# A change to a kernel

A Trainium2 kernel in Tile. Each change is traced through the code before it is run; then its result is given, and at the end why.

## The inputs

From the reference program:

~~~python
D_MODEL = 1024
BATCH = 1
SEQ = 512
DEPTH = 2
CHUNK = 64
N_A_LAYERS = DEPTH // 2
N_B_LAYERS = DEPTH - N_A_LAYERS
A_HEADS = 8
A_KEY_DIM = 128
A_VAL_DIM = D_MODEL // A_HEADS
A_FORGET_DIM = A_HEADS * A_KEY_DIM
A_IN_DIM = 2 * A_FORGET_DIM + 2 * D_MODEL
B_HEADS = 16
B_HEAD_DIM = D_MODEL // B_HEADS
B_DIM = B_HEADS * B_HEAD_DIM
B_PAST_CHUNKS = 8
B_BAND = (B_PAST_CHUNKS + 1) * CHUNK
REL_CLIP = 256
N_REL = REL_CLIP + CHUNK
FFN_DIM = -(-8 * D_MODEL // (3 * 256)) * 256
NORM_EPS = 1e-6
N_MOD = 6
MASK_VALUE = -1e30
MIN_FORGET = 1e-30
kernel_name = "yoco_hgrn2_chunk_band_attention_trunk"
_drawn_inputs = setup_inputs
def setup_inputs(seed: int = 0) -> dict:
    key = jax.random.key(seed)
    ks = jax.random.split(key, 24)
    f32 = jnp.float32
    nrm = lambda k, shape, s: jax.random.normal(k, shape, f32) * s
    D = D_MODEL
    return {
        "x": nrm(ks[0], (BATCH, SEQ, D), 1.0),
        "c": nrm(ks[1], (BATCH, D), 1.0),
        "mod_w": nrm(ks[2], (DEPTH, D, N_MOD * D), 0.5 * D ** -0.5),
        "mod_b": nrm(ks[3], (DEPTH, N_MOD * D), 0.02),
        "norm_mix": 1.0 + nrm(ks[4], (DEPTH, D), 0.02),
        "norm_ffn": 1.0 + nrm(ks[5], (DEPTH, D), 0.02),
        "ffn_w_in": nrm(ks[6], (DEPTH, D, 2 * FFN_DIM), D ** -0.5),
        "ffn_w_out": nrm(ks[7], (DEPTH, FFN_DIM, D), FFN_DIM ** -0.5),
        "a_w_in": nrm(ks[8], (N_A_LAYERS, D, A_IN_DIM), D ** -0.5),
        "a_w_out": nrm(ks[9], (N_A_LAYERS, D, D), D ** -0.5),
        "a_lb": nrm(ks[10], (N_A_LAYERS, A_FORGET_DIM), 1.0),
        "a_out_norm": 1.0 + nrm(ks[11], (N_A_LAYERS, A_VAL_DIM), 0.02),
        "kv_norm": 1.0 + nrm(ks[12], (D,), 0.02),
        "kv_mod_w": nrm(ks[13], (D, 2 * D), 0.5 * D ** -0.5),
        "kv_mod_b": nrm(ks[14], (2 * D,), 0.02),
        "kv_w": nrm(ks[15], (D, 2 * B_DIM), D ** -0.5),
        "b_w_q": nrm(ks[16], (N_B_LAYERS, D, B_DIM), D ** -0.5),
        "b_w_o": nrm(ks[17], (N_B_LAYERS, B_DIM, D), B_DIM ** -0.5),
        "b_rel_bias": nrm(ks[18], (N_B_LAYERS, N_REL, B_HEADS), 0.5),
        "final_norm": 1.0 + nrm(ks[19], (D,), 0.02),
    }
def setup_inputs(seed=0):
    import zlib
    import numpy as np
    out = dict(_drawn_inputs(seed))
    spreads = {}
    factors = {'norm_mix': 8.0,
     'norm_ffn': 6.835,
     'a_out_norm': 8.0,
     'kv_norm': 8.0,
     'kv_mod_b': 8.0,
     'b_rel_bias': 2.705,
     'final_norm': 2.838}
    for name, (base, spread) in spreads.items():
        noise = np.random.default_rng([zlib.crc32(name.encode()), seed]).standard_normal(out[name].shape)
        drawn = base * np.exp(spread * noise) if base else spread * noise
        out[name] = __import__('jax').numpy.asarray(drawn.astype(out[name].dtype))
    for name, factor in factors.items():
        out[name] = (out[name] * factor).astype(out[name].dtype)
    return out
~~~

## The kernel

This version passes the check below. Parts that the changes do not touch are left out, as marked.

~~~python
from contextlib import ExitStack
import numpy as np
import concourse.bass as bass
import concourse.tile as tile
from concourse import mybir
from concourse._compat import with_exitstack
F32 = mybir.dt.float32
F32R = mybir.dt.float32r
U8 = mybir.dt.uint8
AF = mybir.ActivationFunctionType
ALU = mybir.AluOpType
P = 128
D = 1024
S = 512
KT = D // P
NB = S // P
FF = 2816
FT = FF // P
AH = 8
BH = 16
BD = 64
NREL = 320
EPS = 1e-6
NEG = -1e30
MIN_FORGET = 1e-30
C_C = 0
C_MB = 8
C_KVB = C_MB + 96
C_NM = C_KVB + 16
C_NF = C_NM + 16
C_KVN = C_NF + 16
C_FIN = C_KVN + 8
C_LB = C_FIN + 8
C_ON = C_LB + 8
NCOL = C_ON + 1
FAST = (0, 1)
PLAIN = 4
CUT, WRITE_AT = 256, 11
# ... lines 39 to 44 stand in the diff
GATES = {1: (), 2: (), 3: (0, 1), 4: (2, 3)}
@with_exitstack
def trunk(ctx: ExitStack, tc: tile.TileContext, d, out):
    nc = tc.nc
    T, A, V, G = nc.tensor, nc.scalar, nc.vector, nc.gpsimd
    cst = ctx.enter_context(tc.tile_pool(name="cst", bufs=1))
    wp = ctx.enter_context(tc.tile_pool(name="wp", bufs=3))
    sm = ctx.enter_context(tc.tile_pool(name="sm", bufs=3))
    pp = ctx.enter_context(tc.tile_pool(name="pp", bufs=8, space=bass.MemoryType.PSUM))
    def bank(name):
        return pp.tile([P, S], F32, tag="ps", name=name)
    cols = cst.tile([P, NCOL], F32, tag="cols", name="cols")
    nc.sync.dma_start(cols, d["cols"])
    ident = cst.tile([P, P], F32, tag="ident", name="ident")
    nc.sync.dma_start(ident, d["ident"])
    h = [cst.tile([P, S], F32, tag=f"h{j}", name=f"h{j}") for j in range(KT)]
    ones = cst.tile([P, P], F32, tag="ones", name="ones")
    V.memset(ones, 1.0)
    mean_col = cst.tile([P, 1], F32, tag="mean", name="mean")
    V.memset(mean_col, 1.0 / D)
    V.memset(sm.tile([P, 48], F32, tag="pad", name="pad", bufs=1), 0.0)
    eps = cst.tile([P, 1], F32, tag="eps", name="eps")
    V.memset(eps, EPS)
    nhalf = cst.tile([P, 8], F32, tag="nhalf", name="nhalf")
    V.memset(nhalf, -0.5)
    lb = cst.tile([P, AH], F32, tag="lb", name="lb")
    oml = cst.tile([P, AH], F32, tag="oml", name="oml")
    lbt = sm.tile([P, AH], F32, tag="lbt", name="lbt")
    V.tensor_sub(lbt, cols[:, C_LB:C_LB + AH], cols[:, C_LB:C_LB + AH])
    lbe = sm.tile([P, AH], F32, tag="lbe", name="lbe")
    A.activation(lbe, lbt, AF.Exp)
    lbr = sm.tile([P, AH], F32, tag="lbr", name="lbr")
    V.reciprocal(lbr, lbe)
    lbs = sm.tile([P, AH], F32, tag="lbs", name="lbs")
    V.tensor_mul(lbs, lbe, lbr)
    V.tensor_sub(lb, lbs, lbs)
    V.tensor_scalar(oml, lb, -1.0, 1.0, op0=ALU.mult, op1=ALU.add)
    cact = cst.tile([P, KT], F32, tag="cact", name="cact")
    csig = sm.tile([P, KT], F32, tag="csig", name="csig")
# ... lines 84 to 93 stand in the diff
            A.activation(wl, raw, AF.Copy, scale=-1.0)
            G.dma_start(out=wl, in_=raw, accum_op=ALU.add)
        else:
            low = V.tensor_sub(wl, raw, wh)
            if key[0] in ("av", "g", "zf", "q", "ao") or key[1] == "o":
                state["mods_after"] = low
# ... lines 100 to 106 stand in the diff
    def load(n):
        while state["loaded"] < min(n, len(plan)):
            key, src, nk, n_ = plan[state["loaded"]]
            nm = "_".join(str(x) for x in key)
            raws[key] = wp.tile([P, nk, n_], F32, tag="raw", name=f"r_{nm}")
            nc.sync.dma_start(raws[key], src)
            state["loaded"] += 1
    def fetch(i, ahead):
# ... lines 115 to 121 stand in the diff
            ready[key] = split(raw, nk, n, nm, "w", key)
            if key in shifts:
                sh = shifts[key]
                pa = sm.tile([P, S], F32, tag="et", name=f"wsh_{nm}", bufs=2)[:, 0:P]
                V.tensor_scalar_mul(pa, raw[:, 0, :], sh[:, 0:1])
                for kt in range(1, nk):
                    V.scalar_tensor_tensor(pa, raw[:, kt, :], sh[:, kt:kt + 1], pa, op0=ALU.mult, op1=ALU.add)
                partial[key] = pa
            state["split"] += 1
    def weight(key, ahead=SPLIT_AHEAD):
        assert plan[state["used"]][0] == key, (plan[state["used"]][0], key)
        fetch(state["used"], ahead)
        state["used"] += 1
        return ready.pop(key)
    def take(key):
        assert plan[state["used"]][0] == key, (plan[state["used"]][0], key)
        load(state["used"] + LOAD_AHEAD + 1)
        state["used"] += 1
        state["split"] = state["used"]
        return raws.pop(key)
    def mm3(ps, w, kt, u, start, stop):
        wh, wl = w
        uh, ul = u
        T.matmul(ps, wh[:, kt, :], uh, start=start, stop=False)
        T.matmul(ps, wh[:, kt, :], ul, start=False, stop=False)
        T.matmul(ps, wl[:, kt, :], uh, start=False, stop=stop)
    def proj(key, u, res, kts=range(KT)):
        w = weight(key)
        ps = bank("_".join(str(x) for x in key))
        for kt in range(KT):
            mm3(ps, w, kt, u[kt], kt == 0, kt == KT - 1)
            if kt == KT - 1:
                res.append(ps)
            yield
    def proj_tok(key, u, res):
        pss = [bank("_".join(str(x) for x in key) + f"_{b}") for b in range(NB)]
        for kp in range(KT // 2):
            wh, wl = weight(key + (kp,))
            for k2 in range(2):
                kt = 2 * kp + k2
                uh, ul = u[kt]
                for b in range(NB):
                    c = slice(b * P, (b + 1) * P)
                    T.matmul(pss[b], uh[:, c], wh[:, k2, :], start=kt == 0, stop=False)
                    T.matmul(pss[b], uh[:, c], wl[:, k2, :], start=False, stop=False)
                    T.matmul(pss[b], ul[:, c], wh[:, k2, :], start=False, stop=kt == KT - 1)
                    if kt == KT - 1 and b == NB - 1:
                        res += pss
                    yield
    def usplit(pool, tag, src, nm):
        uh = pool.tile([P, S], F32R, tag=tag + "h", name=nm + "h")
        ul = pool.tile([P, S], F32R, tag=tag + "l", name=nm + "l")
# ... lines 174 to 176 left out
    def square_into(acc, j, nm, c=slice(0, S)):
# ... lines 178 to 186 left out
    def mean_square(acc, nm, b0=0, b1=NB):
# ... lines 188 to 191 left out
    def rstd(pst, nm, b0=0, b1=NB):
# ... lines 193 to 198 left out
    def bcast(rs, nm, b0=0, b1=NB):
        n = b1 - b0
        dg = sm.tile([P, NB, P], F32, tag="ut", name=f"{nm}_dg{b0}", bufs=2)
# ... lines 202 to 206 left out
    def rstd_bcast(pst, nm, b0=0, b1=NB):
        return bcast(rstd(pst, nm, b0, b1), nm, b0, b1)
    def scaled(j, a, nm):
        uh = cst.tile([P, S], F32R, tag=f"uh{j}", name=f"{nm}h{j}", bufs=1)
        ul = cst.tile([P, S], F32R, tag=f"ul{j}", name=f"{nm}l{j}", bufs=1)
        state["scaled"] = A.activation(uh, h[j], AF.Identity, scale=a)
        V.scalar_tensor_tensor(ul, h[j], a, uh, op0=ALU.mult, op1=ALU.subtract)
        return uh, ul
    def early_pair(keys, us, acc, nm):
        ws = [weight(k) for k in keys]
        pss = [bank("e_" + "_".join(str(x) for x in k)) for k in keys]
# ... lines 218 to 234 left out
        for i, ps in enumerate(pss):
            t = sm.tile([P, S], F32, tag="et", name=f"{nm}_z{i}", bufs=2)
# ... lines 237 to 239 left out
    def modulated(pool, tag, j, rb, a, sh, nm):
        t = sm.tile([P, S], F32, tag="ut", name=f"{nm}_t{j}", bufs=2)
        V.scalar_tensor_tensor(t, h[j], a, rb, op0=ALU.mult, op1=ALU.mult)
        uh = pool.tile([P, S], F32R, tag=f"{tag}h{j}", name=f"{nm}h{j}", bufs=1)
        ul = pool.tile([P, S], F32R, tag=f"{tag}l{j}", name=f"{nm}l{j}", bufs=1)
# ... lines 245 to 247 left out
    def mod_vectors(names, extra=None):
        steps = [(vectors.index(v), j) for v in names for j in range(KT)]
        ahead = 2 if extra else 1
        rows, raw = {}, None
# ... lines 252 to 260 left out
        for n, (i, j) in enumerate(steps):
            load_row(n + ahead)
            if j == 0:
                raw = sm.tile([P, KT], F32, tag="mcol", name=f"mcol{i}", bufs=2)
# ... lines 265 to 271 left out
    def drain(gen):
        for _ in gen:
            pass
# ... lines 275 to 278 left out
    def residual(j, ps, g, c=slice(0, S)):
        V.scalar_tensor_tensor(h[j][:, c], ps[:, c], g[:, j:j + 1], h[j][:, c], op0=ALU.mult, op1=ALU.add)
    def fast_inputs(fp, rb, a, sh, nm):
        H = S // 2
        his = [fp.tile([P, 8, H], F32R, tag=f"uo{j}", name=f"{nm}_h{j}") for j in range(KT // 2)]
        los = [[cst.tile([P, 2, H], F32R, tag=f"u{'hl'[q % 2]}{2 * j + q // 2}", name=f"{nm}_l{j}_{q}", bufs=1)
                for q in range(4)] for j in range(KT // 2)]
# ... lines 286 to 288 left out
        sp = sh.rearrange("p (j e) -> p j e", e=2)
# ... lines 290 to 301 left out
        def sums(g, late):
# ... lines 303 to 314 left out
            for j in (2 * g, 2 * g + 1):
                v, u_ = y[:, 2:4, j % 2, :], his[j][:, 6:8, :]
                A.activation(u_, v, AF.Copy)
                V.tensor_sub(los[j][3], v, u_)
        return his, los, sums
    def ffn(layer, z0, u, g2, side, finish):
        nm = f"f{layer}"
        fast = layer in FAST
        with tc.tile_pool(name=nm, bufs=1) as fp:
            a = []
            raw_a = {}
            FIRST = FT - 16
            if fast:
                his, los, sums = fast_inputs(fp, *u, nm)
# ... lines 329 to 332 left out
            def activated(n):
                if not fast or n == FT - 1:
                    return sm.tile([P, S], F32, tag="sq", name=f"{nm}_at{n}", bufs=2)
                g, e = divmod(n, 2) if n < FIRST else divmod(n - FIRST, 4)
                if e == 0:
                    tag, m = (f"ab{g}", 2) if n < FIRST else (f"xs{g}", 4)
                    raw_a[n] = fp.tile([P, m, S], F32, tag=tag, name=f"{nm}_ar{n}")
                return raw_a[n - e][:, e, :]
            def kept(n, at):
                a.append(at if fast else usplit(fp, f"a{n}", at, f"{nm}_a{n}"))
            for n in range(PLAIN if fast else FT):
                sg = sm.tile([P, S], F32, tag="ut", name=f"{nm}_s{n}", bufs=2)
                at = activated(n)
                if n == 0:
                    (tg, bg), (tu, bu) = z0
                    A.activation(sg, tg, AF.Silu, bias=bg)
                    V.scalar_tensor_tensor(at, tu, bu, sg, op0=ALU.add, op1=ALU.mult)
                else:
                    res = []
                    drain(proj((nm, n, 0), u, res))
                    if not fast:
                        next(side, None)
                        next(side, None)
                    elif n in (2, 3):
                        sums(1, n == 3)
                    drain(proj((nm, n, 1), u, res))
                    if not fast:
                        next(side, None)
                    A.activation(sg, res[0], AF.Silu)
                    V.tensor_mul(at, res[1], sg)
                kept(n, at)
                if fast and n in (1, 2):
# ... lines 365 to 370 stand in the diff
            def parts(k):
                if isinstance(a[k], tuple):
                    return a[k]
                if not places:
                    tag, m = room.pop(0)
                    t = fp.tile([P, 2 * m, S], F32R, tag=tag, name=f"{nm}_p{k}")
                    places.extend((t[:, 2 * i, :], t[:, 2 * i + 1, :]) for i in range(m))
                ah, al = places.pop(0)
                A.activation(ah, a[k], AF.Copy)
                V.tensor_sub(al, a[k], ah)
                a[k] = ah, al
                return a[k]
            chunks = ((0, 8), (8, 8), (16, 6))
            if fast:
                pss = [bank(f"{nm}_o{n}_0") for n in range(2)]
                for ci, (k0, nk) in enumerate(chunks):
                    ws = [weight((nm, "o", n, ci)) for n in range(2)]
                    for kt in range(nk):
                        k = k0 + kt
                        if k + 1 < FT:
                            parts(k), parts(k + 1)
                        for w, ps in zip(ws, pss):
                            mm3(ps, w, kt, a[k], k == 0, k == FT - 1)
                    for _ in range(2):
                        next(side, None)
                for n, ps in enumerate(pss):
                    residual(n, ps, g2)
                    later = finish(n, slice(0, S))
            for n in range(2 if fast else 0, KT):
                ws = []
                cuts = (slice(0, S),) if n < KT - 1 or not layer else (slice(0, CUT), slice(CUT, S))
                for c in cuts:
                    ps = bank(f"{nm}_o{n}_{c.start}")
                    for ci, (k0, nk) in enumerate(chunks):
                        if c.start == 0:
                            ws.append(weight((nm, "o", n, ci)))
                        for kt in range(nk):
                            k = k0 + kt
                            if c.start and k in later:
                                later.pop(k)()
                            mm3(ps[:, c], ws[ci], kt, [x[:, c] for x in a[k]], k == 0, k == FT - 1)
                        for _ in range(1 + (fast and ci == 0)):
                            next(side, None)
                    residual(n, ps, g2, c)
                    later = finish(n, c)
            drain(side)
    def fast_tiles(fp, nm, slot, activated, kept, side):
        H = S // 2
        ops = {}
        def halves(key, raw, n_, at=NEAR):
            wh, wl = (wp.tile([P, SHIFT + D], F32R, tag="w" + x, name=f"{key}_{x}")[:, at:at + 4 * n_ * P]
                      .rearrange("p (i j c) -> p i j c", i=n_, j=4) for x in "hl")
# ... lines 423 to 425 left out
        def prepare(n):
            m = f"{nm}_{n}"
            c1 = take((nm, n, "c1")).rearrange("p (o j) c -> p o j c", o=2)
            c2 = take((nm, n, "c2")).rearrange("p (o j) c -> p o j c", o=2)
            x1 = fp.tile([P, 2, 4, P], F32, tag="x1", name=f"{m}_x1")
            x2 = fp.tile([P, 2, 4, P], F32, tag="x2", name=f"{m}_x2")
            b11, b21, b22, b12 = c1[:, 0], c1[:, 1], c2[:, 0], c2[:, 1]
            t2, t1, t3, t4 = x1[:, 0], x1[:, 1], x2[:, 0], x2[:, 1]
# ... lines 434 to 442 left out
            yield
            ops[n, 3], = halves(f"{m}_w4", c2[:, 0:1], 1, NEAR if (n - PLAIN) % EVERY else APART)
            yield
        def stream():
            for n in range(PLAIN, FT):
                yield from prepare(n)
        def product(n, i, ps, s, start, stop):
            wh, wl = ops.pop((n, i))
            for j in range(4):
                uh, ul = slot(j, s)
                f = start and j == 0
                T.matmul(ps, wh[:, j, :], uh, start=f, stop=False, skip_group_check=True)
                T.matmul(ps, wh[:, j, :], ul, start=False, stop=False, skip_group_check=True)
                T.matmul(ps, wl[:, j, :], uh, start=False, stop=stop and j == 3, skip_group_check=True)
        chunks = stream()
        done = {"n": 0}
        def ahead(upto):
            while done["n"] < upto and next(chunks, chunks) is not chunks:
                done["n"] += 1
        AHEAD = 2
        for i, n in enumerate(range(PLAIN, FT)):
            at = activated(n)
            r1, r2, r3 = (bank(f"{nm}_r{q}_{n}")[:, 0:H] for q in (1, 2, 3))
            pu = sm.tile([P, 2, H], F32, tag="ut", name=f"{nm}_pu{n}", bufs=2)
            qu = sm.tile([P, 2, H], F32, tag="et", name=f"{nm}_qu{n}", bufs=2)
            p1, u2, p5, u3 = pu[:, 0, :], pu[:, 1, :], qu[:, 0, :], qu[:, 1, :]
            row1, row2 = at[:, H:S], at[:, 0:H]
            ahead(4 * i + 1 + AHEAD)
            product(n, 1, r1, 1, True, True)
            A.activation(p1, r1, AF.Copy)
            product(n, 5, r2, 4, True, True)
            A.activation(p5, r2, AF.Copy)
            ahead(4 * i + 2 + AHEAD)
            product(n, 6, r1, 5, False, True)
            A.activation(u2, r1, AF.Copy)
            product(n, 2, r3, 3, True, True)
            V.tensor_add(p1, r3, p1)
            A.activation(p1, p1, AF.Silu)
            ahead(4 * i + 3 + AHEAD)
            product(n, 7, r1, 6, False, True)
            A.activation(u3, r1, AF.Copy)
            ahead(4 * i + 4 + AHEAD)
            product(n, 3, r2, 7, False, True)
            V.tensor_add(row2, u3, p5)
            V.tensor_add(row1, r2, u2)
            V.tensor_mul(row1, row1, p1)
            product(n, 4, r1, 2, False, True)
            A.activation(p5, r1, AF.Silu)
            last = V.tensor_mul(row2, row2, p5)
            kept(n, at)
            if i % 3:
                state["mods_after"] = last
# ... lines 495 to 500 stand in the diff
    mix = ctx.enter_context(ExitStack())
    hp = mix.enter_context(tc.tile_pool(name="hgrn", bufs=1))
    up = cst
    acc = sm.tile([P, S], F32, tag="nacc", name="acc0", bufs=1)
    first = [bank(f"first{i}") for i in range(6)]
    fraw, mrow, wfs, u, sqs, a1 = {}, {}, {}, {}, {}, []
    def load_mod(j, v):
        if v and j in (0, 2):
            t = hp.tile([P, 3, D], F32, tag="kq", name=f"mrow{v}_{j}", bufs=2)
            for i, k in enumerate((j, 4 + j, 5 + j)):
                mrow[k, 1] = t[:, i, :]
        elif v and j < 4:
            mrow[j, v] = hp.tile([P, D], F32, tag="f", name=f"mrow{v}_{j}", bufs=2)
        elif not v and j in (4, 5):
            if j == 4:
                t = hp.tile([P, NB, D], F32, tag="vt", name="mrow0_4")
                mrow[4, 0], mrow[5, 0] = t[:, 0, :], t[:, 1, :]
        elif not v:
            pool, tag = ((hp, "mraw2"), (mp, "mraw"))[j in (2, 3)]
            mrow[j, v] = pool.tile([P, D], F32, tag=tag, name=f"mrow{v}_{j}", bufs=2)
# ... lines 521 to 525 left out
    def mod_entry(j, v):
        raw = sm.tile([P, 1], F32, tag=f"m{v}", name=f"m{v}_{j}", bufs=4)
        mw = mrow.pop((j, v))
        V.scalar_tensor_tensor(mw, mw, 1.0, crow, op0=ALU.mult, op1=ALU.mult, accum_out=raw)
        r = sm.tile([P, 1], F32, tag=f"a{v}", name=f"a{v}_{j}", bufs=KT)
        if v:
            A.activation(r, raw, AF.Identity, scale=cols[:, C_NM + j:C_NM + j + 1], bias=gb[:, j:j + 1])
        else:
            A.activation(r, raw, AF.Identity, bias=cols[:, C_MB + j:C_MB + j + 1])
        return r
    def high(j):
        wfs[j] = [wp.tile([P, 6, P], F32R, tag="w" + x, name=f"first{j}_{x}") for x in "hl"]
        A.activation(wfs[j][0], fraw[j], AF.Copy)
    def low(j):
        V.tensor_sub(wfs[j][1], fraw[j], wfs[j][0])
    def square(j):
        if j:
            sqs[j] = sm.tile([P, S], F32, tag="sq", name=f"n0_sq{j}", bufs=2)
        A.activation(sqs[j] if j else acc, h[j], AF.Square)
    def rounded(j):
        u[j] = [up.tile([P, S], F32R, tag=f"u{x}{j}", name=f"u00{x}{j}", bufs=1) for x in "hl"]
        A.activation(u[j][0], h[j], AF.Copy, scale=a1[j])
    def rest(j):
        V.scalar_tensor_tensor(u[j][1], h[j], a1[j], u[j][0], op0=ALU.mult, op1=ALU.subtract)
    def normed(j, a):
        t = sm.tile([P, S], F32, tag="ut", name=f"u0_t{j}", bufs=2)
        V.scalar_tensor_tensor(t, h[j], a, rbs, op0=ALU.mult, op1=ALU.mult)
        return t
    def shifted(j, t, sh, between):
        uh = up.tile([P, S], F32R, tag=f"uh{j}", name=f"u0h{j}", bufs=1)
        ul = up.tile([P, S], F32R, tag=f"ul{j}", name=f"u0l{j}", bufs=1)
        A.activation(uh, t, AF.Identity, bias=sh)
        between()
        V.scalar_tensor_tensor(ul, t, sh, uh, op0=ALU.add, op1=ALU.subtract)
# ... lines 560 to 565 left out
        (wh, wl), (uh, ul) = wfs[0], u[0]
# ... lines 567 to 608 left out
    def core(p, kq, f):
# ... lines 610 to 613 left out
        def totals(hh, t):
            n = S // hh
            t2 = t.rearrange("p (n c) -> p n c", c=2)
# ... lines 617 to 626 left out
        ps = bank(f"fine{p}_0")
# ... lines 628 to 653 left out
        ps = bank(f"l32_{p}")
# ... lines 655 to 669 left out
        ps = bank(f"l64_{p}")
# ... lines 671 to 680 left out
        ps = bank(f"l128_{p}")
# ... lines 682 to 725 left out
            oe = sm.tile([P, NB, P], F32, tag="et", name=f"oe{hd}", bufs=2)
# ... lines 727 to 758 left out
    def value_half(x):
        pss = []
# ... lines 761 to 797 left out
    side = mod_vectors(("g1", "sc2", "sh2", "g2"), hp)
# ... lines 799 to 829 left out
        for _ in range(KEEP):
# ... lines 831 to 928 left out
    mraw = hp.tile([P, len(FINE), 32], F32, tag="mraw", name="mraw")
# ... lines 930 to 933 left out
    on = [ons[i // 2][:, i % 2, :] for i in range(AH)]
# ... lines 935 to 939 left out
        for i, _ in enumerate(core(p, *gate[p])):
# ... lines 941 to 949 left out
        w, ps = weight(("ao", n)), bank(f"ao_{n}")
        part.append((w, ps))
        for kt in range(KT - 2):
# ... lines 953 to 956 left out
    drain(side)
# ... lines 958 to 961 left out
    for n in range(KT):
# ... lines 963 to 966 left out
        else:
            res = []
            drain(proj(("ao", n), y, res))
# ... lines 970 to 983 left out
    def finish(n, c):
        if n == 0:
            V.scalar_tensor_tensor(a_kv, mod["sck"], 1.0, cols[:, C_KVN:C_KVN + KT], op0=ALU.add, op1=ALU.mult)
        square_into(acc, n, "n2")
        us.append(scaled(n, a_kv[:, n:n + 1], "us2"))
    shifts[("k", 0)] = shifts[("k", 1)] = mod["shk"]
    with tc.tile_pool(name="mx", bufs=1) as mx:
# ... lines 991 to 994 left out
    with tc.tile_pool(name="attn", bufs=1) as ap:
# ... lines 996 to 1042 left out
        def bvalue_half(x):
            pss = []
# ... lines 1045 to 1064 left out
        def transposes(hd, i, s):
# ... lines 1066 to 1070 left out
            base = pts[hd][:, i * P:(i + 1) * P]
# ... lines 1072 to 1090 left out
                    t = sm.tile([P, S], F32, tag="et", name=f"oraw{p}", bufs=2)
# ... lines 1092 to 1095 left out
        def osplit(j, src):
            uh = ap.tile([P, S], F32R, tag=f"uqh{j}", name=f"oh{j}", bufs=1)
            ul = ap.tile([P, S], F32R, tag=f"uql{j}", name=f"ol{j}", bufs=1)
# ... lines 1099 to 1119 left out
        side = mod_vectors(("sc2b", "sh2b"))
        LAG, LAG2 = 3, 4
        units = [(hd, i) for hd in range(BH) for i in range(NB)]
        live = {}
        credit = CREDIT
        hold = None
        with tc.issue_after(state["modulated_act"].ins):
            A.activation(csig[:, 0:1], cols[:, 0:1], AF.Exp)
        while have["n"] < 1:
            next(fill)
        for k in range(len(units) + LAG2 + 1):
            if k < len(units):
                hd, i = units[k]
                while have["n"] < hd // 2 + 1:
                    next(fill)
                live[k] = scores(hd, i)
            if 0 <= k - LAG < len(units):
                transposes(*units[k - LAG], live.pop(k - LAG))
            m = k - LAG2 - 1
            if m >= 0 and units[m][0] % 2 and units[m][1] == NB - 1:
                output(units[m][0] // 2)
            if k % 3 == 2:
                next(side, None)
            credit += RATES[0] if k < RATES[1] else RATES[2] if k < RATES[3] else RATES[4]
            while credit >= 1 and (hold is None or k >= 8 * (hold - 1) - 1):
                hold = next(fill, None)
                credit -= 1
        drain(fill)
        drain(side)
        acc = sm.tile([P, S], F32, tag="nacc", name="acc3", bufs=1)
        a_f1 = gain_scale(C_NF + KT, mod["sc2b"], "a_f1")
        shifts[("f1", 0, 0)] = shifts[("f1", 0, 1)] = mod["sh2b"]
        us = []
        for n in range(KT):
            if n < len(part):
                w, ps = part[n]
                for kt in (KT - 2, KT - 1):
                    mm3(ps, w, kt, y[kt], False, kt == KT - 1)
            else:
                res = []
                drain(proj(("bo", n), y, res))
                ps = res[0]
            residual(n, ps, mod["g1b"])
            square_into(acc, n, "n3")
            us.append(scaled(n, a_f1[:, n:n + 1], "us3"))
            if n == 3:
                with tc.issue_after(state["scaled"].ins):
                    A.activation(csig[:, 0:1], cols[:, 0:1], AF.Silu)
        z0, rb = early_pair((("f1", 0, 0), ("f1", 0, 1)), us, acc, "n3")
    if 1 in FAST:
        u = rb, a_f1, mod["sh2b"]
    else:
        u = [modulated(up, "u", j, rb, a_f1[:, j:j + 1], mod["sh2b"][:, j:j + 1], "u3") for j in range(KT)]
# ... lines 1173 to 1190 stand in the diff
            got["rs"] = rstd(mean_square(acc, "n4", 0, CUT // P), "n4", 0, CUT // P)
        def write():
            rb = bcast(got["rs"], "n4", 0, CUT // P)
            per = 4
            for j in range(0, KT, per):
                yo = wp.tile([P, per, CUT], F32, tag="raw", name=f"yo{j}")
                for i in range(per):
                    V.scalar_tensor_tensor(yo[:, i, :], h[j + i][:, c], cols[:, C_FIN + j + i:C_FIN + j + i + 1], rb,
                                           op0=ALU.mult, op1=ALU.mult)
                nc.sync.dma_start(head[:, j:j + per, :], yo)
        return {3: mean, WRITE_AT: write}
    def last_tokens():
        sq = sm.tile([P, S], F32, tag="sq", name="n4_sq_last", bufs=2)
        V.tensor_mul(sq[:, CUT:S], h[KT - 1][:, CUT:S], h[KT - 1][:, CUT:S])
        gained(KT - 1)
        nb, b0 = (S - CUT) // P, CUT // P
        pst = bank("n4_ss_last")
        for i, x in enumerate((acc, sq)):
            for b in range(nb):
                T.matmul(pst[:, nb * i + b:nb * i + b + 1], x[:, (b0 + b) * P:(b0 + b + 1) * P], mean_col, start=True, stop=True)
        pts = [[bank(f"y{b}_{e}") for e in range(2)] for b in range(nb)]
        for j in range(KT):
            for b in range(nb):
                T.transpose(pts[b][j // 4][:, (j % 4) * P:(j % 4 + 1) * P], hw[j][:, b * P:(b + 1) * P], ident)
        m1 = sm.tile([P, NB], F32, tag="ms", name="n4_m1")
        V.tensor_scalar_add(m1[:, 0:nb], pst[:, 0:nb], EPS)
        m2 = sm.tile([P, NB], F32, tag="ms", name="n4_m2")
        V.tensor_add(m2[:, 0:nb], m1[:, 0:nb], pst[:, nb:2 * nb])
        rs = sm.tile([P, NB], F32, tag="rs", name="n4_rs")
        G.tensor_tensor(rs[:, 0:nb], m2[:, 0:nb], nhalf[:, 0:nb], op=ALU.pow)
        for b in range(nb):
            yo = wp.tile([P, D], F32, tag="raw", name=f"yt{b}")
            A.activation(yo[:, 0:S], pts[b][0], AF.Copy, scale=rs[:, b:b + 1])
            V.tensor_scalar_mul(yo[:, S:D], pts[b][1], rs[:, b:b + 1])
            nc.sync.dma_start(tail[b], yo)
    ffn(1, z0, u, mod["g2b"], mod_vectors(("g2b",)), finish)
def weight_plan(d):
    plan = []
    one = lambda key, src, nk=KT: plan.append((key, src, nk, P))
# ... lines 1230 to 1235 stand in the diff
            for v in range(2):
                key = ("c1", "c2")[v] if layer in FAST and n >= PLAIN else v
                one((nm, n, key), d["ffn_in"][layer, n, v])
# ... lines 1239 to 1244 stand in the diff
    for p, hds in ((1, (3,)), (2, (4, 5)), (3, (6, 7))):
        if p == 2:
            tok(("av", 1), d["a_v"][1])
        for hd in GATES[p]:
            one(("g", hd), d["a_g"][hd])
        for hd in hds:
            one(("zf", hd), d["a_zq"][hd - 3, 0])
            one(("q", hd), d["a_zq"][hd - 3, 1])
    for hd in GATES[4] + (4, 5, 6, 7):
        one(("g", hd), d["a_g"][hd])
    for n in range(KT):
        one(("ao", n), d["a_out"][n])
    ffn(0)
    one(("k", 0), d["b_k"][0])
    one(("k", 1), d["b_k"][1])
    tok(("bv", 0), d["b_v"][0])
    for p in range(KT):
        if p >= 2:
            one(("k", p), d["b_k"][p])
        one(("bq", p), d["b_q"][p])
        if p == V1_AFTER:
            tok(("bv", 1), d["b_v"][1])
    for n in range(KT):
        one(("bo", n), d["b_o"][n])
    ffn(1)
    return plan
def _blocks(w, nk=None):
    k, n = w.shape
    return np.ascontiguousarray(w.reshape(k // P, P, n // P, P).transpose(2, 1, 0, 3))
def _halves(w):
    k, n = w.shape
    return np.ascontiguousarray(w.reshape(k // 256, 2, P, n // S, S).transpose(3, 0, 2, 1, 4))
def _cols(v):
    return v.reshape(-1, P).T
def _layout(i):
    a = {k: np.asarray(v) for k, v in i.items()}
    r = {}
    r["xT"] = np.ascontiguousarray(a["x"][0].T)
    order = np.concatenate([np.arange(v * D, (v + 1) * D) for v in (0, 1, 2, 4, 3, 5)])
    r["cols"] = np.ascontiguousarray(np.concatenate([
        _cols(a["c"][0]), _cols(a["mod_b"][0][order]), _cols(a["mod_b"][1]), _cols(a["kv_mod_b"]),
        _cols(a["norm_mix"][0]), _cols(a["norm_mix"][1]), _cols(a["norm_ffn"][0]), _cols(a["norm_ffn"][1]),
        _cols(a["kv_norm"]), _cols(a["final_norm"]), _cols(a["a_lb"][0]), _cols(a["a_out_norm"][0])], axis=1))
    mw = np.concatenate([a["mod_w"][0][:, order], a["mod_w"][1], a["kv_mod_w"]], axis=1)
    r["modw"] = np.ascontiguousarray(mw.T).reshape(14, KT, P, D)
    aw = _blocks(a["a_w_in"][0])
    q, z = aw[0:8], aw[8:16]
    fst = np.stack([z[0], q[0], z[1], q[1], z[2], q[2]])
    r["a_first"] = np.ascontiguousarray(fst.transpose(2, 1, 0, 3))
    r["a_zq"] = np.ascontiguousarray(np.stack([z[3:], q[3:]], axis=1))
    r["a_g"] = aw[24:32]
    r["a_v"] = _halves(a["a_w_in"][0][:, 2 * D:3 * D])
    r["a_out"] = _blocks(a["a_w_out"][0])
    fi = np.stack([_blocks(w).reshape(2, FT, P, KT, P).transpose(1, 0, 2, 3, 4) for w in a["ffn_w_in"]])
    for layer in FAST:
        b = fi[layer, PLAIN:].copy()
# ... lines 1301 to 1307 stand in the diff
    r["b_o"] = _blocks(a["b_w_o"][0])
    idx = np.clip(np.arange(S)[None, :] - np.arange(P)[:, None] - 128, 0, NREL - 1)
    r["rel"] = np.ascontiguousarray(a["b_rel_bias"][0][idx].transpose(2, 0, 1))
    r["ident"] = np.eye(P, dtype=np.float32)
    s, t = np.arange(32)[:, None], np.arange(32)[None, :]
    ms = []
    for hh in FINE:
        if hh == 0:
            m = s == t
        else:
            m = (s // (2 * hh) == t // (2 * hh)) & (s % (2 * hh) < hh) & (t % (2 * hh) >= hh)
        ms.append(np.tile(m, (4, 1)))
    r["masks"] = np.ascontiguousarray(np.stack(ms, axis=1).astype(np.float32))
    return r
def kernel(**inputs):
    import concourse.bacc as _bacc
    import concourse.bass_utils as _bu
    arrays = _layout(inputs)
# ... lines 1326 to 1328 left out
    for name, a in arrays.items():
        a = np.ascontiguousarray(a)
        feed[f"in_{name}"] = a
        d[name] = nc.dram_tensor(f"in_{name}", a.shape, mybir.dt.from_np(a.dtype), kind="ExternalInput").ap()
    out = nc.dram_tensor("out", (D * S,), F32, kind="ExternalOutput").ap()
# ... lines 1334 to 1336 left out
    y = np.asarray(res.results[0]["out"]).reshape(D * S)
    return np.concatenate([y[:D * CUT].reshape(D, CUT).T, y[D * CUT:].reshape(S - CUT, D)], axis=0).reshape(1, S, D)
~~~

## The check

Each version is built for the chip and then run in the instruction-level simulator with its race detector on. The run must end, and the outputs must be finite and agree with the reference within bounds. A version can fail by a data race, a semaphore race, a deadlock, NaN or inf, wrong values, a read of memory that it has not written, or a refusal by the build. The simulator fills memory that was never written with NaN and refuses most reads of bytes that still belong to an earlier tile. Tile gives a tile its slot at its first write; tiles of one tag take their slots in the order in which the code first writes them, while other ready work may be reordered; a deadlock over slots is found when the kernel is built.

## Change 1, to the kernel above

~~~diff
--- before.py
+++ after.py
@@ -39,6 +39,8 @@
 FINE = (0, 1, 2, 4, 8, 16)
 SHIFT = 64
 NEAR, APART, EVERY = 16, 24, 4
+OUT, PAIRS, CHUNK = 1, 6, 5
+HELD = (6, 7)
 V1_AFTER, CREDIT, RATES = 1, 3.0, (3.5, 16, 2.0, 56, 1.5)
 KEEP = 5
 EARLY = (3, 5)
@@ -84,10 +86,18 @@
     A.activation(csig, cols[:, C_C:C_C + KT], AF.Sigmoid)
     V.tensor_mul(cact, cols[:, C_C:C_C + KT], csig)
     def by_transfer(key):
+        if key[0] == f"f{OUT}" and key[1] == "o":
+            return 2 <= key[2] < HELD[0]
         return key[0] in [f"f{layer}" for layer in FAST] and key[1] == PLAIN - 1
     def split(raw, nk, n, nm, tag, key):
-        wh = wp.tile([P, nk, n], F32R, tag=tag + "h", name=f"{nm}_h")
-        wl = wp.tile([P, nk, n], F32R, tag=tag + "l", name=f"{nm}_l")
+        if key in spare:
+            wh, wl = spare.pop(key)()
+        elif key[:2] == (f"f{OUT}", "o") and key[2] in HELD:
+            wh, wl = (wp.tile([P, SHIFT + D], F32R, tag=tag + x, name=f"{nm}_{x}")[:, NEAR:NEAR + nk * n]
+                      .rearrange("p (k c) -> p k c", k=nk) for x in "hl")
+        else:
+            wh = wp.tile([P, nk, n], F32R, tag=tag + "h", name=f"{nm}_h")
+            wl = wp.tile([P, nk, n], F32R, tag=tag + "l", name=f"{nm}_l")
         A.activation(wh, raw, AF.Copy)
         state.pop("meanwhile", lambda: None)()
         if by_transfer(key):
@@ -100,7 +110,7 @@
         return wh, wl
     plan = weight_plan(d)
     ready = {}
-    shifts, partial = {}, {}
+    shifts, partial, spare = {}, {}, {}
     state = {"loaded": 0, "split": 0, "used": 0}
     raws = {}
     LOAD_AHEAD, SPLIT_AHEAD = 2, 1
@@ -115,7 +125,7 @@
         load(i + LOAD_AHEAD + 1)
         if i + ahead + 1 < len(plan) and by_transfer(plan[i + ahead + 1][0]):
             ahead += 1
-        while state["split"] < min(i + ahead + 1, len(plan)) and plan[state["split"]][0][-1] not in ("c1", "c2"):
+        while state["split"] < min(i + ahead + 1, len(plan)) and str(plan[state["split"]][0][-1])[0] != "c":
             key, _, nk, n = plan[state["split"]]
             nm = "_".join(str(x) for x in key)
             raw = raws.pop(key)
@@ -365,6 +375,10 @@
                     sums(0, n == 2)
             if fast:
                 fast_tiles(fp, nm, slot, activated, kept, side)
+            if layer == OUT:
+                drain(side)
+                fast_out(fp, nm, a, raw_a, FIRST, g2, finish)
+                return
             room = [("sp0", 1), ("sp1", 1)] + [(f"uo{j}", 2) for j in range(4)] + [("x1", 1), ("x2", 1)]
             room += [(f"ab{g}", 1) for g in range(FIRST // 2)] + [(f"xs{g}", 2) for g in range(4)]
             places = []
@@ -495,6 +509,173 @@
                 next(side, None)
         state["mods_after"] = last
         fetch(state["used"] - 1, 1)
+    def fast_out(fp, nm, a, raw_a, first, g2, finish):
+        H = S // 2
+        row1, row2 = slice(H, S), slice(0, H)
+        K0 = 2 * PAIRS
+        halves = (slice(0, CUT), slice(CUT, S))
+        room = [(cst, f"ul{i}", 1) for i in range(8)] + [(cst, "uh4", 1), (cst, "uh5", 1)]
+        room = [(fp, f"sp{i}", 1) for i in range(10)] + room + [(fp, "sp10", 1), (cst, "uh6", 1), (cst, "uh7", 1)]
+        room += [(mp, "mraw", 2), (mp, "mraw", 2), (mp, "crow", 2), (fp, "xs0", 4)]
+        room += [(fp, f"ab{g}", 2) for g in range(2)] + [(fp, "xs1", 4)]
+        units = []
+        def unit():
+            if not units:
+                pool, tag, m = room.pop(0)
+                kw = {"bufs": 2} if tag == "mraw" else {"bufs": 1}
+                t = pool.tile([P, m, S], F32R, tag=tag, name=f"{nm}_u{len(room)}", **kw)
+                units.extend(t[:, i, :] for i in range(m))
+            return units.pop(0)
+        def split_plain(k):
+            if not isinstance(a[k], tuple):
+                ah, al = unit(), unit()
+                A.activation(ah, a[k], AF.Copy)
+                V.tensor_sub(al, a[k], ah)
+                a[k] = ah, al
+            return a[k]
+        order = (PAIRS - 1,) + tuple(range(first // 2, PAIRS - 1)) + tuple(range(first // 2))
+        sums_at = dict(zip(order, ("uo0", "uo1", "uo2", "uo3", "xs2", "xs3")))
+        slots = {}
+        def pair(j):
+            k = 2 * j
+            base = k if k < first else first + 4 * ((k - first) // 4)
+            return raw_a[base][:, k - base:k - base + 2, :]
+        def two(x):
+            return x.rearrange("p (a c) -> p a c", a=2)
+        def prepare_pairs():
+            for j in order:
+                r = pair(j)
+                y0 = sm.tile([P, 2, H], F32, tag="et", name=f"{nm}_y{j}", bufs=2)
+                y2 = sm.tile([P, 2, H], F32, tag="ut", name=f"{nm}_z{j}", bufs=2)
+                V.tensor_add(y0[:, 0, :], r[:, 0, row2], r[:, 1, row2])
+                V.tensor_sub(y0[:, 1, :], y0[:, 0, :], r[:, 0, row1])
+                yield
+                V.tensor_sub(y2[:, 0, :], r[:, 0, row1], r[:, 0, row2])
+                V.tensor_sub(y2[:, 1, :], r[:, 1, row1], y0[:, 1, :])
+                yield
+                t = fp.tile([P, 8, H], F32R, tag=sums_at[j], name=f"{nm}_q{j}")
+                for i, y in enumerate((y0, y2)):
+                    A.activation(t[:, 2 * i:2 * i + 2, :], y, AF.Copy)
+                    V.tensor_sub(t[:, 4 + 2 * i:6 + 2 * i, :], y, t[:, 2 * i:2 * i + 2, :])
+                    yield
+                oh, ol, m = two(unit()), two(unit()), two(unit())
+                A.activation(oh, r[:, :, row1], AF.Copy)
+                A.activation(m[:, 0, :], r[:, 1, row2], AF.Copy)
+                V.tensor_sub(ol, r[:, :, row1], oh)
+                V.tensor_sub(m[:, 1, :], r[:, 1, row2], m[:, 0, :])
+                slots[j] = {1: (oh[:, 0, :], ol[:, 0, :]), 3: (oh[:, 1, :], ol[:, 1, :]), 2: (m[:, 0, :], m[:, 1, :])}
+                slots[j].update({4 + i: (t[:, i, :], t[:, 4 + i, :]) for i in range(4)})
+                yield
+        ops = {}
+        def one(i, q, raw):
+            at = APART if q == 7 and i % 2 == 0 else NEAR
+            wh, wl = (wp.tile([P, SHIFT + D], F32R, tag="w" + x, name=f"{nm}_o{i}_{q}{x}")[:, at:at + PAIRS * P]
+                      .rearrange("p (j c) -> p j c", j=PAIRS) for x in "hl")
+            A.activation(wh, raw, AF.Copy)
+            V.tensor_sub(wl, raw, wh)
+            ops[i, q] = wh, wl
+        def weights(i):
+            def got(x):
+                return take((nm, "o", i, x))
+            def temp(n_):
+                return fp.tile([P, PAIRS, P], F32, tag=f"x{n_}", name=f"{nm}_t{n_}_{i}")
+            b11 = got("c11")
+            one(i, 1, b11)
+            yield
+            b12, t1 = got("c12"), temp(1)
+            V.tensor_sub(t1, b12, b11)
+            one(i, 5, t1)
+            yield
+            b22, t2 = got("c22"), temp(2)
+            V.tensor_sub(t2, b22, t1)
+            one(i, 6, t2)
+            yield
+            b21 = got("c21")
+            one(i, 2, b21)
+            t3 = temp(1)
+            V.tensor_sub(t3, b22, b12)
+            V.tensor_sub(t2, b21, t2)
+            yield
+            one(i, 7, t3)
+            yield
+            one(i, 3, b22)
+            yield
+            one(i, 4, t2)
+            yield
+        def stream():
+            for i in range(4):
+                yield from weights(i)
+        chunks = stream()
+        done = {"n": 0}
+        def ahead(upto):
+            while done["n"] < upto and next(chunks, chunks) is not chunks:
+                done["n"] += 1
+        def product(i, q, ps, s, start):
+            wh, wl = ops.pop((i, q))
+            for j in range(PAIRS):
+                uh, ul = slots[j][s]
+                f = start and j == 0
+                T.matmul(ps, wh[:, j, :], uh, start=f, stop=False, skip_group_check=True)
+                T.matmul(ps, wh[:, j, :], ul, start=False, stop=False, skip_group_check=True)
+                T.matmul(ps, wl[:, j, :], uh, start=False, stop=j == PAIRS - 1, skip_group_check=True)
+        def onto(n, c, ps):
+            V.scalar_tensor_tensor(h[n][:, c], ps, g2[:, n:n + 1], h[n][:, c], op0=ALU.mult, op1=ALU.add)
+        prep = prepare_pairs()
+        pss = [bank(f"{nm}_o{n}_0") for n in range(2)]
+        for ci in range(2):
+            ws = [weight((nm, "o", n, ci)) for n in range(2)]
+            for kt in range(CHUNK):
+                k = K0 + CHUNK * ci + kt
+                for k2 in (k, min(k + 1, FT - 1)):
+                    split_plain(k2)
+                for w, ps in zip(ws, pss):
+                    mm3(ps, w, kt, a[k], k == K0, k == FT - 1)
+        for n, ps in enumerate(pss):
+            residual(n, ps, g2)
+        for n in range(2, HELD[0]):
+            ps = bank(f"{nm}_o{n}_0")
+            for ci in range(2):
+                w = weight((nm, "o", n, ci))
+                for kt in range(CHUNK):
+                    k = K0 + CHUNK * ci + kt
+                    mm3(ps, w, kt, a[k], k == K0, k == FT - 1)
+                    if kt != 2:
+                        next(prep, None)
+                    if n == HELD[0] - 1 and ci and kt in (1, 3):
+                        ahead((kt + 1) // 2)
+            residual(n, ps, g2)
+        drain(prep)
+        def beside():
+            t = fp.tile([P, 2, D], F32R, tag="uo0", name=f"{nm}_o6_w")
+            return [t[:, e, NEAR:NEAR + CHUNK * P].rearrange("p (k c) -> p k c", k=CHUNK) for e in range(2)]
+        spare[nm, "o", HELD[0], 1] = beside
+        for i in range(4):
+            n0, n1 = 2 * i, 2 * i + 1
+            r1, r2, r3 = (bank(f"{nm}_or{q}_{i}")[:, 0:H] for q in (1, 2, 3))
+            for at, (q, ps, s, start, n, c) in enumerate((
+                    (1, r1, 1, True, n0, row1), (5, r2, 4, True, n1, row2), (6, r1, 5, False, n1, row1),
+                    (2, r3, 3, True, n0, row1), (7, r1, 6, False, n1, row2), (3, r2, 7, False, n1, row1),
+                    (4, r1, 2, False, n0, row2))):
+                ahead(7 * i + at + 3)
+                product(i, q, ps, s, start)
+                onto(n, c, ps)
+            if n0 not in HELD:
+                finish(n0, slice(0, S))
+                finish(n1, slice(0, S))
+        ws = {n: [weight((nm, "o", n, ci)) for ci in range(2)] for n in HELD[::-1]}
+        later, step = {}, 0
+        for c, ns in zip(halves, (HELD[::-1], HELD)):
+            for n in ns:
+                ps = bank(f"{nm}_o{n}_{c.start}h")
+                for ci in range(2):
+                    for kt in range(CHUNK):
+                        k = K0 + CHUNK * ci + kt
+                        if c.start and step in later:
+                            later.pop(step)()
+                        step += bool(c.start)
+                        mm3(ps[:, c], ws[n][ci], kt, [x[:, c] for x in a[k]], k == K0, k == FT - 1)
+                residual(n, ps, g2, c)
+                later = finish(n, c) or later
     mods = ctx.enter_context(ExitStack())
     mp = mods.enter_context(tc.tile_pool(name="mods", bufs=2))
     crow = mp.tile([P, D], F32, tag="crow", name="crow", bufs=1)
@@ -1173,18 +1354,21 @@
     acc = sm.tile([P, S], F32, tag="nacc", name="acc4", bufs=1)
     head = out[0:D * CUT].rearrange("(j p s) -> p j s", p=P, s=CUT)
     tail = out[D * CUT:D * S].rearrange("(b p d) -> b p d", p=P, d=D)
-    hw = []
+    hw, held = [], {}
     def gained(n):
-        t = cst.tile([P, S], F32, tag=f"uh{n}", name=f"hw{n}", bufs=1)[:, 0:S - CUT]
+        if n % 2 == 0:
+            held["t"] = cst.tile([P, 2, S - CUT], F32, tag=f"uh{n // 2}", name=f"hw{n}", bufs=1)
+        t = held["t"][:, n % 2, :]
         A.activation(t, h[n][:, CUT:S], AF.Copy, scale=cols[:, C_FIN + n:C_FIN + n + 1])
         hw.append(t)
     def finish(n, c):
-        if c.start:
+        if c.start and n == KT - 1:
             last_tokens()
             return None
         square_into(acc, n, "n4", c)
-        if n < KT - 1:
+        if n < KT - 1 and c.stop == S:
             gained(n)
+        if n != HELD[0] or c.stop == S:
             return None
         got = {}
         def mean():
@@ -1230,6 +1414,22 @@
     def tok(key, src):
         for kp in range(KT // 2):
             plan.append((key + (kp,), src[kp], 2, S))
+    def out_plan(nm, layer):
+        def plain(n, ci):
+            k0 = 2 * PAIRS + CHUNK * ci
+            one((nm, "o", n, ci), d["ffn_out"][layer, n, :, k0:k0 + CHUNK, :], CHUNK)
+        for ci in range(2):
+            for n in range(2):
+                plain(n, ci)
+        for n in range(2, HELD[0]):
+            for ci in range(2):
+                plain(n, ci)
+        for i in range(4):
+            for x, c, e in (("c11", 0, 0), ("c12", 1, 0), ("c22", 1, 1), ("c21", 0, 1)):
+                one((nm, "o", i, x), d["ffn_out"][layer, 2 * i + c, :, e * PAIRS:(e + 1) * PAIRS, :], PAIRS)
+        for n in HELD[::-1]:
+            for ci in range(2):
+                plain(n, ci)
     def ffn(layer):
         nm = f"f{layer}"
         for n in range(FT):
@@ -1239,6 +1439,9 @@
         chunks = tuple(enumerate(((0, 8), (8, 8), (16, 6))))
         first = 2 if layer in FAST else 0
         order = [(n, c) for c in chunks for n in range(first)] + [(n, c) for n in range(first, KT) for c in chunks]
+        if layer == OUT:
+            out_plan(nm, layer)
+            return
         for n, (ci, (k0, nk)) in order:
             one((nm, "o", n, ci), d["ffn_out"][layer, n, :, k0:k0 + nk, :], nk)
     tok(("av", 0), d["a_v"][0])
@@ -1301,7 +1504,9 @@
         for v, parts in enumerate((((0, 0), (0, 1)), ((1, 1), (1, 0)))):
             fi[layer, PLAIN:, v] = np.concatenate([b[:, c, :, k::2, :] for c, k in parts], axis=2)
     r["ffn_in"] = np.ascontiguousarray(fi)
-    r["ffn_out"] = np.stack([_blocks(w) for w in a["ffn_w_out"]])
+    fo = np.stack([_blocks(w) for w in a["ffn_w_out"]])
+    fo[OUT] = fo[OUT][:, :, list(range(0, 2 * PAIRS, 2)) + list(range(1, 2 * PAIRS, 2)) + list(range(2 * PAIRS, FT)), :]
+    r["ffn_out"] = fo
     r["b_k"] = _blocks(a["kv_w"][:, :D])
     r["b_v"] = _halves(a["kv_w"][:, D:])
     r["b_q"] = _blocks(a["b_w_q"][0])
~~~

### Trace

1. The diff in order.
   - Constants `OUT, PAIRS, CHUNK = 1, 6, 5` and `HELD = (6, 7)`.
   - `by_transfer` takes layer 1 output keys 2 to 5. `split` gains a `spare` place and a shifted view for columns 6 and 7.
   - `fetch` stops at any key whose last part starts with "c".
   - `ffn` branches to `fast_out`, which touches pool tags `sp*`, `x1/x2`, `uo*`, `xs*`, `ab*`, `ul*`, `uh4..7`, `mraw`, `crow`, `wh/wl`, `raw` and the banks `ps`.
   - `gained` packs two blocks into one `uh` tile, and `finish` now follows `HELD`.
   - `out_plan` and `_layout` reorder the layer 1 output weights.

2. Algebra. With rows `row1 = H:S` and `row2 = 0:H`, and K split into even and odd tiles, `y0` holds S1 = A21+A22 and S2 = S1−A11. `y2` holds S3 = A11−A21 and S4 = A12−S2. The weights are t1 = b12−b11, t2 = b22−t1, t3 = b22−b12, and finally `V.tensor_sub(t2, b21, t2)`, which is −T4.
   - r1 runs P1, P1+P6, then +P7, then −P4. r2 runs P5, then P5+P3. r3 is P2.
   - `onto` gives n0,row1 = P1+P2 and n1,row2 = P5+(P1+P6+P7).
   - It gives n1,row1 = (P1+P6)+(P5+P3) and n0,row2 = P1+P6+P7−P4.
   - All four are the Winograd results, with P5 counted once in each place. `slots[j][4+i]` pairs `t[:, i]` with `t[:, 4+i]`, where the two loop trips put high and low parts. Closed.

3. Layout. `_blocks` yields [n, p, k, c], so `fo[OUT][:, :, list]` permutes k: 0,2,..,10, then 1,3,..,11, then 12..21. `("c12", 1, 0)` reads column 2i+1 and even tiles, which is b12; c22 and c21 likewise. Plain keys start at k0 = 12 and 17, five each, ending at 21. Correct.

4. Key order. `out_plan` emits (0,0),(1,0),(0,1),(1,1), then 2 to 5, then c11,c12,c22,c21 for each i, then (7,0),(7,1),(6,0),(6,1). The loops call in that order, with `HELD[::-1]` for the last. `take` sets `state["split"] = state["used"]`, so the final `weight` calls resume at (7,0). The assertions hold.

5. Does a held pair deadlock the three `wh` slots? At weight (1,1), index 3, `plan[5]` is (2,1), which is by transfer, so `ahead` becomes 2 and index 5 is split. Its slot belongs to index 2, (0,1), whose matmuls stand later in the code.
   - Those matmuls need `split_plain` copies for k = 17..21, whose places come from `sp*`, `ul*`, `uh4` and `uh5`. None of them needs index 5.
   - First writes within one tag keep code order while other ready work may be reordered, so the later copies may go ahead of the waiting one. There is no cycle.
   - At (0,1), index 4 takes the slot of (1,0), already used. From index 4 on, each new split takes the slot of an earlier, emitted product.

6. The product stream. Seven yields per i are in product order 1,5,6,2,7,3,4. `ahead(7 * i + at + 3)` leaves three live operands, and the fourth takes the slot of a product already emitted. In the last plain column `ahead(1)` and `ahead(2)` add two beside weight (5,1): three. Raw b22 is the last of the four to be read, and nothing before `one(i, 3, b22)` needs the load of c12 of the next i. `temp(1)` is reused for t3 after t1's readers.

7. Units. Plain k = 12..21 takes 20: `sp0..9`, `ul0..7`, `uh4`, `uh5`. Six pairs take 18 more. The room holds 10+8+2+1+2+4+2+4+4+4 = 41 against 38.
   - The order is pairs 5,3,4,0,1,2. `xs0` holds n = 6..9, pairs 3 and 4, and is first reused at pair 0. `ab0` is reused in pair 1, after pair 0 read it; `ab1` and `xs1` in pair 2.
   - `xs2` and `xs3` hold n = 14..20, split before `prepare_pairs` reaches pairs 1 and 2. `mraw` and `crow` are reused after `drain(side)`.
   - `gained` uses `uh0..3`, apart from `uh4..7`. No live tile is overwritten.

8. The four held weights. (7,0), (7,1) and (6,0) take the three slots; (6,1) goes to `beside`, in `uo0`. That tag held pair 5's sums, whose last reader is product 3 of i = 3, emitted earlier. The view ends at 16+640, inside 1024. Closed.

9. Finish. Columns 0 to 5 go through with `slice(0, S)`. Then 7 and 6 for the first half square into `acc`, and 6 returns `{3: mean, WRITE_AT: write}`.
   - In the second half steps 0..9 are column 6: step 3 runs `mean`. `finish(6, ...)` squares, calls `gained(6)` and returns None; `or later` keeps key 11.
   - Step 11 lies in column 7 and runs `write`. Then `last_tokens` adds column 7's square and `gained(7)`, using the tile from n = 6. `hw` is in order 0..7.

10. Accumulation and engines. Each running product has `start` only for its first matmul on its own bank, and later ones add after VectorE has read. The Trainium skill's PSUM page allows a synchronised read inside a group, and VectorE takes one PSUM tensor input in `onto`. The accumulating DMA is issued by `G`, as the DMA page requires for accumulate and for casts to float32r. Three banks per i, one at a time afterwards, stay within eight.

11. Space in layer 1, bytes per partition, printed large tiles.
    - `cst`: h 16384, uh/ul 32768, cols, ident and ones 1732, in all 50884.
    - `wp`: 3×4096 + 6×4352 = 38400. `sm`: et, ut, sq and nacc 14336, pad 192. `mp`: 12288.
    - `fp`: uo 32768, ab 12288, xs 32768, x1/x2 8192, sp 11×2048 = 22528, in all 108544.
    - The sum is 224644, plus roughly 2.4 KB of small columns. The earlier form had 8192 for `sp0`, `sp1`, so growth is 14336.
    - The Trainium skill's SBUF page gives 229376 active bytes and about 212992 after a 16 KiB descriptor scratch. The sum fits the first and not the second. How much scratch the builder is given stands in the left-out lines 1326 to 1328, so the limit cannot be settled here. It remains an open risk of a refusal.

12. Weighing. The algebra, weight order, slot lifetimes, held weights and deferred output all close. The riskiest new access is the reuse of raw activation tiles as unit space, closed by the pair order in `order`. The one open point is space, which would be met first, at the build, if the scratch is the full 16 KiB. No printed line fixes that, so the forecast is a pass with that reservation.

Verdict before the run: it passes the check (chance of passing: 70 in 100).

### Result

The version passed the check.

## Why change 1 passed

A near version deadlocked:

~~~text
DeadlockException: Deadlock detected!
Tile f1_t2_0_12457 (needed by I-12458, InstTensorTensor from kernel.py::598) is waiting for a slot of tag 'x2' of pool 'f1' (bufs=1); all of that tag's slots are held by f1_t2_0_12424.
Tile r_f1_o_1_c22_12547 (needed by I-12548, InstDMACopy from kernel.py::122) is waiting for a slot of tag 'raw' of pool 'wp' (bufs=3); all of that tag's slots are held by r_f1_o_0_c21_12407, r_f1_o_1_c11_12422, r_f1_o_1_c12_12449.
If the tiles on a line above must be live at the same time, raise bufs= for their tag or give some of them another tag.
  line 1540, in kernel: with tile.TileContext(nc) as tc:
~~~

From that version to this one:

~~~diff
--- before.py
+++ after.py
@@ -595,6 +595,5 @@
             t3 = temp(1)
             V.tensor_sub(t3, b22, b12)
-            t4 = temp(2)
-            V.tensor_sub(t4, b21, t2)
+            V.tensor_sub(t2, b21, t2)
             yield
             one(i, 7, t3)
@@ -602,5 +601,5 @@
             one(i, 3, b22)
             yield
-            one(i, 4, t4)
+            one(i, 4, t2)
             yield
         def stream():
~~~

The tightest new reuse is tag `x2`, which has one slot: `temp` makes `tag=f"x{n_}"` in `fp`, opened with `bufs=1`. In `weights`, t2 is written by `V.tensor_sub(t2, b22, t1)` and still read when the last difference is formed.

The passing line `V.tensor_sub(t2, b21, t2)` writes in place, so it asks for no second slot. The near version has `t4 = temp(2)` and `V.tensor_sub(t4, b21, t2)`. Its t4 takes its slot at that subtraction, yet the subtraction reads t2, which holds the only slot. The instruction waits on its own operand.

The message names this: `f1_t2_0_12457`, needed by `I-12458`, waits for tag `x2`, held by `f1_t2_0_12424`. Both names begin `f1_t2_0` because `temp` builds them from the same n_ and i; only the trailing number differs. The `raw` line is likely a consequence. The stuck subtraction reads c21, so `r_f1_o_0_c21_12407` stays held along with c11 and c12 of the next i, and the c22 load waits.

By contrast, t3 may reuse `x1`: its write reads b22 and b12, and t1's readers stand before it. The deciding rule, a slot taken at first write, comes from the checker's terms; that the only slot is still held here by the tile which the subtraction reads comes from the message.

On a chip. No chip run of this version is shown, and a pass in the simulator leaves that open.

The trace in hindsight. The forecast was right. Its reasons close most slot reuses, but the `x2` slot is untested: step 2 quotes `V.tensor_sub(t2, b21, t2)` only for its algebra, and step 6 follows only `temp(1)`.

Step 5 is false in "From index 4 on, each new split takes the slot of an earlier, emitted product". With three slots, index 5 takes that of index 2, (0,1), whose matmuls come later, as the same step says. The statement holds from index 6, which takes index 3's slot after column pair 0 and 1 is finished. Step 5 also names `sp*` among the places of k = 17..21: `sp0` to `sp9` go to k = 12..16, and k = 17..21 take only `ul0` to `ul7`, `uh4` and `uh5`, which leaves its conclusion standing.

Step 10's "one at a time afterwards" is false of the end: `last_tokens` holds `pst` and the four banks of `pts` together. That is five, still within eight.

Step 11's sum of 224644 recounts, as do the 41 units against 38 in step 7. Its "roughly 2.4 KB" and its limit rest on left-out lines. The pass settles that doubt for the build.

To carry over. When a change computes a new tile from an older one of the same tag in a pool with `bufs=1`, check whether the new tile's first write reads the older tile. If it does and the tag has only one slot, the slot can never be freed, whereas writing in place needs none.
